# A change to a kernel

A Trainium2 kernel in raw Bass for eight cores. Each change is traced through the code before it is run; then its result is given, and at the end why.

## The inputs

From the reference program:

~~~python
D_MODEL = 1024
BATCH = 16
SEQ = 2048
DEPTH = 2
EPS = 1e-6
POOL_WINDOWS = (2, 4, 8, 16)
POOL_GROUPS = 4
POOL_DH = D_MODEL // 8
POOL_WIDTH = POOL_GROUPS * POOL_DH
CONV_WIDTH = D_MODEL // 2
CONV_K = 3
AB_IN = POOL_WIDTH + 3 * CONV_WIDTH
AB_OUT = POOL_WIDTH + CONV_WIDTH
SGU_CHUNK = 128
SGU_GROUPS = 4
SGU_DH = D_MODEL // 8
SGU_WIDTH = SGU_GROUPS * SGU_DH
SB_HEADS = 8
SB_DH = 64
SB_WIDTH = SB_HEADS * SB_DH
SB_BLOCK = 128
CD_IN = 2 * SGU_WIDTH + 3 * SB_WIDTH
CD_OUT = SGU_WIDTH + SB_WIDTH
D_FF = 4 * D_MODEL
N_AB = (DEPTH + 1) // 2
N_CD = DEPTH // 2
kernel_name = 'hybrid_pool_conv_sgu_stickbreak_trunk'
def setup_inputs(seed: int = 0) -> dict:
    key = jax.random.key(seed)
    ks = jax.random.split(key, 20)
    nrm = jax.random.normal
    f32 = jnp.float32
    res_scale = 1.0 / math.sqrt(2 * DEPTH)
    return {
        'x': nrm(ks[0], (BATCH, SEQ, D_MODEL), f32),
        'mix_norm_g': 1.0 + 0.01 * nrm(ks[1], (DEPTH, D_MODEL), f32),
        'mlp_norm_g': 1.0 + 0.01 * nrm(ks[2], (DEPTH, D_MODEL), f32),
        'ab_w_in': nrm(ks[3], (N_AB, D_MODEL, AB_IN), f32) * D_MODEL ** -0.5,
        'pool_w': nrm(ks[4], (N_AB, POOL_GROUPS, POOL_DH, POOL_DH), f32) * POOL_DH ** -0.5,
        'pool_scale': 1.0 + 0.02 * nrm(ks[5], (N_AB, POOL_GROUPS, POOL_DH), f32),
        'conv_w': nrm(ks[6], (N_AB, CONV_K, CONV_WIDTH), f32) * CONV_K ** -0.5,
        'conv_b': 0.01 * nrm(ks[7], (N_AB, CONV_WIDTH), f32),
        'ab_w_out': nrm(ks[8], (N_AB, AB_OUT, D_MODEL), f32) * AB_OUT ** -0.5 * res_scale,
        'cd_w_in': nrm(ks[9], (N_CD, D_MODEL, CD_IN), f32) * D_MODEL ** -0.5,
        'sgu_norm_g': 1.0 + 0.01 * nrm(ks[10], (N_CD, SGU_WIDTH), f32),
        'sgu_norm_b': 0.01 * nrm(ks[11], (N_CD, SGU_WIDTH), f32),
        'sgu_w': nrm(ks[12], (N_CD, SGU_GROUPS, SGU_CHUNK, SGU_CHUNK), f32) * SGU_CHUNK ** -0.5,
        'sgu_b': 1.0 + 0.01 * nrm(ks[13], (N_CD, SGU_GROUPS, SGU_CHUNK), f32),
        'cd_w_out': nrm(ks[14], (N_CD, CD_OUT, D_MODEL), f32) * CD_OUT ** -0.5 * res_scale,
        'mlp_w1': nrm(ks[15], (DEPTH, D_MODEL, D_FF), f32) * D_MODEL ** -0.5,
        'mlp_w2': nrm(ks[16], (DEPTH, D_FF, D_MODEL), f32) * D_FF ** -0.5 * res_scale,
        'final_norm_g': 1.0 + 0.01 * nrm(ks[17], (D_MODEL,), f32),
    }
~~~

## The kernel

This version passes the check below. Parts that the changes do not touch are left out, as marked.

~~~python
import contextlib
import collections
import numpy as np
import concourse.bass as bass
import concourse.mybir as mybir
from concourse.bass_utils import run_bass_kernel_spmd
F32 = mybir.dt.float32
BF16 = mybir.dt.bfloat16
AF = mybir.ActivationFunctionType
ALU = mybir.AluOpType
NCORES = 8
SEQ = 2048
D = 1024
NSEQ = 2
UT = 1024
TT = 512
EPS = 1e-6
RING = 10
NTMP = 3
NV = 5
NP = 3
NWQ = 3
NWK = 2
NCARRY = 16
PW = 514
AVB = 4
BANK0 = 5
NBANK = 3
STAGES = (("F", 0, 0), ("M", 0, 0), ("F", 0, 1), ("M", 0, 1), ("S", 0, 0), ("F", 1, 0), ("M", 1, 0),
          ("F", 1, 1), ("M", 1, 1), ("S", 0, 1), ("S", 1, 0), ("S", 1, 1))
LAST = len(STAGES) - 1
B_L0IN, B_L0OUT, B_MLP, B_U, B_VV, B_V, B_K, B_Q, B_L1OUT = 0, 16, (24, 116), 88, 92, 96, 100, 104, 108
NBLK = 180
SQ = ((slice(0, 2), slice(2, 4), 0), (slice(4, 6), slice(6, 8), 4),
      (slice(2, 4), slice(6, 8), 2), (slice(1, 4, 2), slice(5, 8, 2), 1))
SQ_AFTER = {4: (0,), 5: (1,), 6: (0, 2), 7: (1, 2)}
def _blk(W, col0):
    return np.ascontiguousarray(
        W[:, col0:col0 + 128].reshape(8, 128, 128).transpose(1, 0, 2)).reshape(128, 1024)
def _mov(W, col0):
    m = W[:, col0:col0 + 512].reshape(4, 2, 128, 512).transpose(0, 2, 1, 3)
    return [np.ascontiguousarray(m[i]).reshape(128, 1024) for i in range(4)]
def _prep_weights(inp):
# ... lines 44 to 51 left out
    def mlp_blocks(l):
        w1 = inp["mlp_w1"][l]
        w2 = inp["mlp_w2"][l]
        for q in range(2):
            for j in range(16):
                blocks.append(_blk(w1, (q * 16 + j) * 128))
            for c in range(8):
                for f in range(2):
                    r = q * 2048 + f * 1024
                    blocks.append(_blk(w2[r:r + 1024], c * 128))
# ... lines 62 to 76 left out
    def col(v, n):
        return v.reshape(n, 128).T
# ... lines 79 to 102 left out
    tril = np.tile((j <= k).astype(np.float32), (1, 4))
    sg = np.concatenate([wT, tril, np.tile(inp["sgu_b"][0].reshape(1, 512), (128, 1))],
                        axis=1).astype(np.float32)
    return dict(wblk=wblk, cf=cf, cb=cb, sg=sg)
class Group:
    def __init__(self, gid, n, k, m, ph, t, i, q, tick, nt, hf):
        self.gid, self.n, self.k, self.m, self.ph = gid, n, k, m, ph
        self.kind, self.s, self.u = STAGES[n]
        self.t, self.i, self.q, self.tick, self.nt, self.hf = t, i, q, tick, nt, hf
        self.bs = self.tn = -1
        self.wts = ()
def w2_order(n):
    first = [(c, t, None) for c in range(4) for t in range(2)] + [(c, 0, None) for c in range(4, 8)]
    if n != LAST:
        return first + [(c, 1, None) for c in range(4, 8)]
    return first + [(c, 1, hf) for hf in range(2) for c in range(4, 8)]
def groups():
    out = []
    tick = 0
    def put(n, k, m, ph, t, i, q=0, nt=1, hf=None):
        nonlocal tick
        out.append(Group(len(out), n, k, m, ph, t, i, q, tick, nt, hf))
        tick += nt
    for n, (kind, s, u) in enumerate(STAGES):
# ... lines 127 to 180 left out
def kept_use(b):
    if b >= B_L1OUT:
        return b % 2
    if b >= B_V:
        return 2
    if b >= B_U:
        return 0
    if b >= B_MLP[0]:
        return int(b % 4 == 0 or b >= B_U - 8)
    return int(b >= B_L0OUT or b < 8)
class Visit:
    def __init__(self, v, s, u, tq, a, c, r):
        self.v, self.s, self.u, self.tq, self.a, self.c, self.r = v, s, u, tq, a, c, r
        self.nch = u * 2 + tq + 1
        self.first, self.end = c == self.nch - 1, c == 0
        self.w = [(r + e + 1) * 128 if self.first else 512 for e in range(2)]
        self.tick = None
class Plan:
    def __init__(self):
# ... lines 200 to 202 left out
        for g in self.groups:
            self.by[(g.n, g.k)] = g
            self.start.setdefault(g.n, g.tick)
        self.end = self.groups[-1].tick + self.groups[-1].nt
        self.mm0 = {n: self.by[(n, 0 if STAGES[n][0] == "S" else 32)].tick for n in range(len(STAGES)) if STAGES[n][0] != "M"}
        self.weights()
        self.attention()
        self.aux()
        self.banks()
        self.spread()
    def tick_m(self, n, m):
        return self.by[(n, m + (32 if STAGES[n][0] == "F" else 0))].tick
    def gid_m(self, n, m):
        return self.by[(n, m + (32 if STAGES[n][0] == "F" else 0))].gid
    def weights(self):
        pos = 0
# ... lines 219 to 222 left out
        for g in self.groups:
            ws = []
            for b in blocks_of(g):
                key = (g.n, b)
                if key not in live:
# ... lines 228 to 230 left out
                    if use == kept_use(b):
                        self.seen[b] = pos
                    self.loads.append(dict(pos=pos, b=b, slot=pos % RING, first=g.gid, last=g.gid, fresh=use <= kept_use(b),
                                           keep=use == kept_use(b)))
                    pos += 1
                ws.append(live[key])
                self.loads[live[key]]["last"] = g.gid
            g.wts = tuple(ws)
        self.load_at = collections.defaultdict(list)
# ... lines 240 to 247 left out
    def attention(self):
        S = self.start
        spans = {(0, 0): (S[1] + 20, S[3] + 10), (0, 1): (S[3] + 20, S[6] + 5), (1, 0): (S[6] + 20, S[8] + 10), (1, 1): (S[8] + 20, S[11] - 12)}
        rate = np.ones(self.end + 64)
        for g in self.groups:
            if g.ph in ("u", "vv", "v", "k", "q"):
# ... lines 254 to 265 left out
        for (s, u), (a0, a1) in spans.items():
            vs = []
            for tq in range(2):
                for a in range(4):
                    for c in range(u * 2 + tq, -1, -1):
                        for r in (0, 2):
                            x = Visit(len(self.visits), s, u, tq, a, c, r)
                            self.visits.append(x)
                            vs.append(x)
# ... lines 275 to 282 left out
        for x in self.visits:
            self.qk_at[x.tick] = x
            if x.r == 2:
                self.av_at[x.tick + AVLAG] = x
        assert len(self.qk_at) == len(self.visits) and len(self.av_at) * 2 == len(self.visits)
        at = collections.defaultdict(list)
        self.sig_at, self.scan_at, self.cy_at, self.sub_at, self.tr_at = (collections.defaultdict(list) for i in range(5))
# ... lines 290 to 292 left out
                self.sig_at[x.tick - 1 + SIG * e].append(it)
                for h in range(2):
                    self.scan_at[x.tick + SCAN + 2 * e + h].append((x, e, h))
                self.cy_at[x.tick + CARRY + 2 * e].append(it)
                self.sub_at[x.tick + SUB + 2 * e].append(it)
                self.tr_at[x.tick + TURN + 2 * e].append(it)
    def carry(self, x, e):
        return (x.v * 2 + e) % NCARRY
    def before(self, x):
        return self.visits[x.v - 2]
    def aux(self):
        self.aux_at = collections.defaultdict(list)
        self.pb_at = collections.defaultdict(list)
        self.norm_at = {}
        for n, (kind, s, u) in enumerate(STAGES):
            T = self.start[n]
            if kind == "F":
                for p in range(8):
                    g = self.by[(n, 4 * p + 2)]
                    off = (3, 4, 5, 5)[3 - g.i]
                    self.pb_at[T + 4 * p + off].append(g)
                    self.aux_at[T + 4 * p + off + 4].append(("map", n, p))
            if kind == "M":
                for i in range(8):
                    self.aux_at[T + (10, 12, 14, 16, 18, 20, 22, 24)[i]].append(("sgu", n, i))
                continue
            self.norm_at[("r2", n, 0)] = self.tick_m(n, R2A)
            self.norm_at[("r2", n, 1)] = self.tick_m(n, R2B)
            if n != LAST:
                self.norm_at[("nrm", n, 0)] = self.tick_m(n, 109) + 1
                self.norm_at[("nrm", n, 1)] = self.start[n + 1] + (JOIN if (kind, STAGES[n + 1][0]) == ("S", "F") else 3)
            else:
                self.norm_at[("nrm", n, 0)] = self.tick_m(n, 111)
                self.norm_at[("half", n, 0)] = self.tick_m(n, 114)
                self.norm_at[("half", n, 1)] = self.end
                self.half_at = {self.tick_m(n, 114): (0, 0, 4), self.end: (0, 4, 8), self.end + 1: (1, 0, 8)}
        self.aux_at[self.tick_m(0, 8)].append(("bias",))
        self.norm_at[("x", 0, 1)] = 6
        self.pre = {}
        for n in (0, 2, 5):
            for t in range(2):
                b = self.mm0[n] + 16 + 60 * t
                self.pre[(n, t)] = b
                self.norm_at[("pre", n, t)] = b + 39
        for key, tick in self.norm_at.items():
            self.aux_at[tick].append(key)
        assert max(len(x) for x in self.aux_at.values()) <= 2
    def banks(self):
        self.aux_bs = {("warm",): 0, ("x", 0, 0): 1}
        bs, tn = 2, 0
        for g in self.groups:
            for tick in range(g.tick, g.tick + g.nt):
                for a in self.aux_at.get(tick, ()):
                    self.aux_bs[a] = bs
                    bs += 1
                if tick == g.tick:
                    g.bs = bs
                    bs += 1
            if g.ph in ("w1", "w2"):
                g.tn = tn
                tn += 1
        for a in self.aux_at.get(self.end, ()):
            self.aux_bs[a] = bs
            bs += 1
    def spread(self):
        tab = lambda: collections.defaultdict(list)
        self.sq_at, self.sum_at, self.tree_at, self.mul_at = tab(), tab(), tab(), tab()
        self.xl_at, self.hl_at, self.spill_at, self.out_at, self.ml_at, self.dsp_at = tab(), tab(), tab(), tab(), tab(), tab()
        for n, (kind, s, u) in enumerate(STAGES):
            if kind == "M":
                continue
            for t in range(2):
                for c in range(8):
                    a = self.tick_m(n, 4 + c + 8 * t)
                    self.sq_at[a].append(("r2", n, c, t))
                    if c % 2:
                        self.sum_at[a + 1].append(("r2", n, c // 2, t))
                    if c % 4 == 3:
                        self.tree_at[a + 1].append(("r2", n, c // 4, t))
            for i, (c, t, hf) in enumerate(w2_order(n)):
                if hf is not None:
                    continue
                g = self.by[(n, i + 96 + (32 if kind == "F" else 0))]
                e = g.tick + g.nt - 1
                self.sq_at[e + 1].append(("nrm", n, c, t))
                if c % 2:
                    self.sum_at[e + 1].append(("nrm", n, c // 2, t))
                if kind == "F":
                    self.spill_at[e + 2].append((n, c, t))
            for t in range(2):
                a = self.norm_at.get(("nrm", n, t))
                if a is None:
                    continue
                for c in range(8):
                    b = a + 1 + (c if n == 4 and t == 1 else c // 3)
                    self.mul_at[b].append((n, c, t))
                    if kind == "S":
                        self.out_at[b + 1].append((n, c, t))
        for c in range(8):
            self.sq_at[XSQ + c // 2].append(("x", 0, c, 1))
        for (n, t), b in self.pre.items():
            for c in range(8):
                self.xl_at[b + 3 * c].append((n, t, 0, c))
                self.sq_at[b + 3 * c + 4].append(("pre", n, c, t))
                if c % 2:
                    self.sum_at[b + 3 * c + 5].append(("pre", n, c // 2, t))
                if c % 4 == 3:
                    self.tree_at[b + 3 * c + 6].append(("pre", n, c // 4, t))
                self.xl_at[b + 36 + 3 * c].append((n, t, 1, c))
                self.mul_at[b + 43 + 3 * c].append(("pre", n, c, t))
        for n in (0, 2, 5, 7):
            for t in range(2):
                for c in range(8):
                    a = self.start[n + 2] - 4 + 2 * (t * 8 + c) if STAGES[n + 2][0] == "F" else self.start[n + 1] + HLOAD + t * 8 + c
                    self.hl_at[a].append((n + 2, c, t))
        for t in range(2):
            for c in range(8):
                self.hl_at[self.start[5] + 6 + 12 * t + c].append((5, c, t))
        for n in (10, 11):
            for t in range(2):
                a = self.norm_at[("nrm", n - 1, t)]
                for c in range(3):
                    self.hl_at[self.tick_m(n - 1, 100) if t == 0 else self.start[n] + 1 + c].append((n, c, t))
                for c in (3, 4):
                    self.hl_at[a + 1].append((n, c, t))
                for c in (5, 6, 7):
                    self.hl_at[a + 2 + c // 3].append((n, c, t))
        for n in (4, 9, 10, 11):
            for t in range(2):
                if n in (4, 9):
                    self.ml_at[self.start[n - 1] + 25 + 9 * t].append((n, t, None))
                    for a in range(4):
                        self.ml_at[self.start[n - 1] + 30 + 4 * t + a].append((n, t, a))
                else:
                    self.ml_at[self.tick_m(n - 1, 20 + 2 * t)].append((n, t, None))
                    for a in range(4):
                        s, u = STAGES[n][1:]
                        av = max(x.tick + AVLAG for x in self.visits if (x.s, x.u, x.a, x.tq) == (s, u, a, t))
                        self.ml_at[max(self.tick_m(n - 1, 24 + 4 * t + a), av + 5)].append((n, t, a))
        self.ao = {}
        for x in self.visits:
            if x.end and x.r == 2:
                self.ao[(x.s, x.u, x.a, x.tq)] = len(self.ao)
                self.dsp_at[x.tick + AVLAG + 1].append(x)
def relu_engine(g):
    return "dve" if g.q == 0 and g.m in (22, 23) else "act"
def square_engine(g):
    return "act" if relu_engine(g) == "act" and (g.i % 2 == 0 or not 16 <= g.m < 32) else "pool"
def add_engine(g):
    return "dve" if g.hf is not None or g.q == 1 and g.i == 7 else "pool"
RATE_IN = 0.3
RATE_OUT = 0.6
RATE_M = 0.6
RATE_IN2 = 0.3
JOIN0 = 108
JOIN1 = 10
GAP = 5
AVLAG = 15
SIG = 0
JOIN = 6
R2A = 26
R2B = 27
KEEP = 2
RELOAD = 0
HLOAD = 8
SCAN = -1
CARRY = 1
SUB = 1
TURN = 3
WARM = 48
XSQ = 1
NEXT_F = {0: 2, 2: 5, 5: 7}
class Quiet:
    def then_inc(self, sem, step):
        return self
    def put(self, *a, **k):
        return self
    matmul = activation = tensor_tensor = tensor_scalar = scalar_tensor_tensor = tensor_tensor_scan = put
    tensor_copy = memset = bn_stats = bn_aggr = dma_start = dma_start_transpose = put
class Lane:
    def __init__(self, marks, eng):
        self.marks, self.eng, self.passed = marks, eng, {}
        self.do = Quiet() if eng is None else eng
    def wait_ge(self, name, value):
        if self.eng is not None and self.passed.get(name, 0) < value:
            self.passed[name] = value
            self.eng.wait_ge(self.marks.sems[name], value)
class Marks:
    def __init__(self):
        self.at, self.count, self.sems = {}, {}, {}
    def inc(self, name, *keys, step=1):
        self.count[name] = self.count.get(name, 0) + step
        for key in keys:
            self.at[key] = (name, self.count[name])
        return self.sems.get(name), step
    def land(self, name, *keys):
        return self.inc(name, *keys, step=16)
    def due(self, *key):
        return self.at.get(key, ("", 0)) if not self.sems else self.at[key]
    def restart(self, sems):
        self.count, self.sems = {}, sems
class Trunk:
    def __init__(self):
        nc = self.nc = bass.Bass("TRN2", target_bir_lowering=False, dynamic_dma_scratch_size=4096)
        self.P = Plan()
        self.marks = Marks()
        self.xT = nc.dram_tensor("xT", [NSEQ, D, SEQ], F32, kind="ExternalInput").ap()
        self.wblk = nc.dram_tensor("wblk", [NBLK, 128, 1024], F32, kind="ExternalInput").ap()
        self.cf_d = nc.dram_tensor("cf", [128, 144], F32, kind="ExternalInput").ap()
        self.cb_d = nc.dram_tensor("cb", [128, 640], F32, kind="ExternalInput").ap()
        self.sg_d = nc.dram_tensor("sg", [128, 1536], F32, kind="ExternalInput").ap()
        self.oT = nc.dram_tensor("oT", [NSEQ, D, SEQ], F32, kind="ExternalOutput").ap()
        self.hsp = nc.dram_tensor("hsp", [NSEQ, D, SEQ], F32, kind="Internal").ap()
        self.wbf = nc.dram_tensor("wbf", [NBLK, 128, 1024], BF16, kind="Internal").ap()
        self.csp = nc.dram_tensor("csp", [NSEQ, 4, 128, SEQ], BF16, kind="Internal").ap()
        self.dspl = nc.dram_tensor("dspl", [NSEQ, 4, 128, SEQ], BF16, kind="Internal").ap()
# ... lines 509 to 511 left out
    def sb(self, name, shape, dt, off=None):
        n = 1
        for s in shape[1:]:
            n *= s
        nbytes = (n * (4 if dt == F32 else 2) + 31) // 32 * 32
        if off is None:
            off = self.off
            self.off += nbytes
            assert self.off <= self.lim, (name, self.off)
            return self.nc.alloc_sbuf_tensor_at(name, list(shape), dt, offset=off)
        assert off + nbytes <= self.lim, (name, off + nbytes)
        return self.nc.alloc_sbuf_tensor_at(name, list(shape), dt, offset=off), off + nbytes
    def alloc(self):
# ... lines 525 to 551 left out
        self.Pr = sb("P", [128, NP, 2, PW], F32)
# ... lines 553 to 561 left out
        for i in range(2):
# ... lines 563 to 569 left out
            self.PB.append(t)
            t, o = sb("ps%d" % i, [128, 528], F32, o)
            self.PS.append(t)
        o = o0
# ... lines 574 to 579 left out
        self.ps = [nc.alloc_psum_tensor("ps%d" % i, [128, 1024], F32) for i in range(4)]
        self.ones = self.cb[:, 0:128]
        self.zeros = self.cb[:, 128:640]
    def bank(self, bs):
        i = BANK0 + bs % NBANK
        return self.ps[i // 2][:, (i % 2) * 512:(i % 2) * 512 + 512]
    def gcol(self, j):
        return self.cf[:, j:j + 1]
    @staticmethod
    def ts(t):
        return slice(t * TT, (t + 1) * TT)
    @staticmethod
    def gs(u, t):
        return slice(u * UT + t * TT, u * UT + (t + 1) * TT)
    def last_mm(self, n, t=1):
        P = self.P
        if STAGES[n][0] == "M":
            return ("mm", P.by[(n, 39 if t else 38)].gid)
        return ("mm", P.gid_m(n, 111) if t else P.gid_m(n, 107))
    def before_pair(self, n, p):
        P = self.P
        g = P.by[(n, 4 * p)]
        if g.t == 1:
            return next((n, q) for q in range(8) if (P.by[(n, 4 * q)].i, P.by[(n, 4 * q)].t) == (g.i, 0))
        if g.u == 0:
            return None
        m = next(m for m in range(n - 1, -1, -1) if STAGES[m] == ("F", g.s, 0))
        return next((m, q) for q in range(8) if (P.by[(m, 4 * q)].i, P.by[(m, 4 * q)].t) == (g.i, 1))
    def ff(self, j):
        return (self.mix, j) if j < 8 else (self.ffB, j - 8)
    def sq_rows(self, kind):
        return {"r2": (self.ffB, self.ffBf), "nrm": (self.X2, self.X2f), "half": (self.X2, self.X2f),
                "pre": (self.X1, self.X1f), "x": (self.X1, self.X1f)}[kind]
    def ms_of(self, kind, t):
        return self.ms[:, {"r2": t, "nrm": 2, "pre": 3, "x": 2 + t, "half": 2 + t}[kind], :]
    def staged(self, n, c, t):
        if n in (10, 11) and c < 3:
            return self.stg[:, c, :].rearrange("p (a n) -> p a n", a=2)
        if n in (10, 11) and c < 5:
            r = 4 + 2 * (c - 3)
            return self.X2f[:, r:r + 2, t * 256:(t + 1) * 256]
        return self.h[:, c, self.ts(t)].rearrange("p (a n) -> p a n", a=2)
    def out_buf(self, n, c, t):
        if n + 1 < len(STAGES) and STAGES[n + 1][0] == "F":
            if c % 2:
                return self.stg[:, (4 * t + c // 2) % 3, :].rearrange("p (a n) -> p a n", a=2)
            return self.X2f[:, c:c + 2, t * 256:(t + 1) * 256]
        if c % 2 == 0:
            return self.mixf[:, c:c + 2, t * 256:(t + 1) * 256]
        return self.ffBf[:, c - 1:c + 1, t * 256:(t + 1) * 256]
    def half_buf(self, c, hf):
        F = self.mixf if c < 4 else self.ffBf
        return F[:, 2 * (c % 4):2 * (c % 4) + 2, 256 + hf * 128:384 + hf * 128]
    def tensor_program(self, pe):
        P, due, inc = self.P, self.marks.due, self.marks.inc
        pe.wait_ge(*due("ones"))
        pe.wait_ge(*due("zeros"))
        for i in range(WARM):
            pe.do.matmul(self.bank(0), lhsT=self.ones, rhs=self.zeros, start=True, stop=True, skip_group_check=True)
        for i in range(4):
            pe.wait_ge(*due("sum", "x", 0, i, 0))
            ins = pe.do.matmul(self.bank(1), lhsT=self.ones, rhs=self.X1[:, SQ[i][2], 0:TT], start=i == 0, stop=i == 3, skip_group_check=True)
        ins.then_inc(*inc("pe_small", ("small", ("x", 0, 0))))
        for g in P.groups:
            for tick in range(g.tick, g.tick + g.nt):
                for a in P.aux_at.get(tick, ()):
                    self.pe_small(pe, a)
                if tick in P.av_at:
                    self.pe_value(pe, P.av_at[tick])
                if tick in P.qk_at:
                    self.pe_logits(pe, P.qk_at[tick])
                self.pe_main(pe, g, tick - g.tick)
        for a in P.aux_at.get(P.end, ()):
            self.pe_small(pe, a)
    def pe_main(self, pe, g, half):
        P, due, inc = self.P, self.marks.due, self.marks.inc
        ts = self.ts(g.t)
        out = self.bank(g.bs)
        if half == 0 and g.bs > 3:
            pe.wait_ge(*due("free", g.bs - 3))
        fine = None
        src = self.X2
        if g.ph in ("xb", "gc", "pa", "gb"):
            src = self.X1
            if g.n == 0:
                if g.q in (0, 2) and g.ph == "xb":
                    fine = [("x", 0, c, g.t) for c in range(8)]
            else:
                pe.wait_ge(*due("x1", g.n, 7, g.t))
        elif g.ph == "out":
            src = self.X1 if g.n in (10, 11) else self.mix
            if g.kind == "F":
                for i in range(3, -1, -1):
                    pe.wait_ge(*due("conv", g.n, i, g.t))
                    pe.wait_ge(*due("pool", g.n, i, g.t))
            else:
                pe.wait_ge(*due("c_in", g.n, g.t))
                for a in range(4):
                    pe.wait_ge(*due("d_in", g.n, g.t, a))
        elif g.ph == "w1":
            pe.wait_ge(*due("x2", g.n, 7, g.t))
        elif g.ph == "w2":
            for j in range(15, -1, -1):
                pe.wait_ge(*due("ff", g.n, g.q, j, g.t))
        elif g.ph == "u" and g.i == 0:
            fine = [("xm", g.n, c, g.t) for c in range(8)]
        if g.ph == "w2" and g.hf is not None:
            ts = slice(TT + g.hf * 256, TT + g.hf * 256 + 256)
            out = out[:, 0:256]
        halves = (half,) if g.nt == 2 else range(len(g.wts)) if g.ph == "w2" else (0,)
        nf = 2 if g.ph == "w2" else 1
        for f in halves:
            for w in g.wts if g.ph in ("vv", "v") else (g.wts[f],):
                pe.wait_ge(*due("ring", w))
            for k in range(8):
                if fine is not None:
                    pe.wait_ge(*due(*fine[k]))
                if g.ph in ("vv", "v"):
                    n = g.i
                    lhsT = self.X2[:, k, n * 128:(n + 1) * 128]
                    rhs = self.ring[:, g.wts[k // 2] % RING, (k % 2) * 512:(k % 2) * 512 + 512]
                else:
                    lhsT = self.ring[:, g.wts[f] % RING, k * 128:(k + 1) * 128]
                    rhs = (src if g.ph != "w2" else (self.mix, self.ffB)[f])[:, k, ts]
                ins = pe.do.matmul(out, lhsT=lhsT, rhs=rhs, start=f == 0 and k == 0, stop=f == nf - 1 and k == 7, skip_group_check=True)
        if half == g.nt - 1:
            ins.then_inc(*inc("pe_main", ("mm", g.gid)))
    def pe_small(self, pe, a):
        P, due, inc = self.P, self.marks.due, self.marks.inc
        bs = P.aux_bs[a]
        out = self.bank(bs)
        if bs > 3:
            pe.wait_ge(*due("free", bs - 3))
        if a[0] == "map":
            g = P.by[(a[1], 4 * a[2] + 2)]
            pg = 3 - g.i
            pe.wait_ge(*due("diff", g.n, g.q))
            ins = pe.do.matmul(out, lhsT=self.cb[:, 768 + pg * 128:896 + pg * 128], rhs=self.PB[g.q % 2][:], start=True, stop=True, skip_group_check=True)
        elif a[0] == "sgu":
            pe.wait_ge(*due("vn", a[1], a[2]))
            pe.wait_ge(*due("wmt"))
            for g in range(4):
                gs = slice(g * 128, (g + 1) * 128)
                ins = pe.do.matmul(out[:, gs], lhsT=self.vn[a[2] % NV][:, gs], rhs=self.wmt[:, gs], start=True, stop=True, skip_group_check=True)
        elif a[0] == "bias":
            pe.wait_ge(*due("wmt"))
            ins = pe.do.matmul(out, lhsT=self.ones, rhs=self.wmt[:], start=True, stop=True, skip_group_check=True)
        else:
            kind, n, t = a
            cols = self.ts(t) if kind != "half" else slice(TT + t * 256, TT + t * 256 + 256)
            if kind == "half":
                out = out[:, 0:256]
            X = self.sq_rows(kind)[0]
            rows = (0, 2) if kind in ("r2", "pre") else (0, 4, 2, 1)
            for i, r in enumerate(rows):
                if kind in ("r2", "pre"):
                    pe.wait_ge(*due("tree", kind, n, i, t))
                elif kind == "half" and i < 2:
                    pe.wait_ge(*due("sum", "nrm", n, i, 1))
                else:
                    pe.wait_ge(*due("sum", kind, n, i, t))
                ins = pe.do.matmul(out, lhsT=self.ones, rhs=X[:, r, cols], start=i == 0, stop=i == len(rows) - 1, skip_group_check=True)
        ins.then_inc(*inc("pe_small", ("small", a)))
    def pe_logits(self, pe, x):
# ... lines 744 to 748 left out
        for e in range(2):
            il = x.tq * 4 + x.r + e
            for h in range(2):
                hp = slice(h * 64, (h + 1) * 64)
                ins = pe.do.matmul(self.ps[e][:, h * 512:h * 512 + x.w[e]], lhsT=self.qT[hp, x.a, il * 128:(il + 1) * 128],
                                rhs=self.kT[hp, x.a, x.c * 512:x.c * 512 + x.w[e]], start=True, stop=True, skip_group_check=True)
        ins.then_inc(*inc("pe_logits", ("logits", x.v)))
    def pe_value(self, pe, x):
        due, inc = self.marks.due, self.marks.inc
        G = x.v // 2
# ... lines 759 to 764 left out
        i = AVB
        av = self.ps[i // 2][:, (i % 2) * 512:(i % 2) * 512 + 512]
        for j in range(4):
            q0 = j * 128 if x.first else 0
            for h in range(2):
                ins = pe.do.matmul(av[h * 64:(h + 1) * 64, q0:512],
                                lhsT=self.V[:, x.c * 4 + j, x.a * 128 + h * 64:x.a * 128 + (h + 1) * 64],
                                rhs=self.Wk[:, G % NWK, j * 2 + h, q0:512], start=x.first and j == 0, stop=x.end and j == 3, skip_group_check=True)
        ins.then_inc(*inc("pe_value", ("value", G)))
    def ao_before(self, x):
        return self.P.ao[(x.s, x.u, x.a, x.tq)] - 1
    def scalar_program(self, act):
        P, due, inc = self.P, self.marks.due, self.marks.inc
        act.wait_ge(*due("cf"))
        act.do.activation(out=self.rtmp[:, 0, 0:1], in_=self.cf[:, 72:73], func=AF.Ln).then_inc(*inc("act_warm", ("act_warm",)))
# ... lines 780 to 782 left out
        for g in P.groups:
            for tick in range(g.tick, g.tick + g.nt):
                if tick == g.tick + g.nt - 1:
                    self.act_main(act, g)
                self.act_beside(act, tick)
        for tick in range(P.end, P.end + 10):
            self.act_beside(act, tick)
    def act_main(self, act, g):
        P, due, inc = self.P, self.marks.due, self.marks.inc
        ts = self.ts(g.t)
        ps = self.bank(g.bs)
        prev = STAGES[g.n - 1][0] if g.n else ""
        if g.ph == "xb":
            if g.q >= 2:
                act.wait_ge(*due("conv_set", g.n, g.q - 2))
            elif g.n:
                act.wait_ge(*due("gated", g.n - 1, 7) if prev == "M" else due(*self.last_mm(g.n - 1)))
            act.wait_ge(*due("mm", g.gid))
            act.do.activation(out=self.CY[g.q % 2][:], in_=ps, func=AF.Copy).then_inc(
                *inc("act_free", ("free", g.bs), ("y0", g.n, g.q)))
        elif g.ph == "pa":
# ... lines 804 to 807 left out
            if g.q >= 2:
                act.wait_ge(*due("small", ("map", g.n, g.q - 2)))
            act.wait_ge(*due("mm", g.gid))
            act.do.activation(out=self.PA[p][:, 16:528], in_=ps, func=AF.Copy).then_inc(
                *inc("act_free", ("free", g.bs), ("pa", g.n, g.q)))
        elif g.ph == "out":
# ... lines 814 to 823 left out
        elif g.ph == "w1" and relu_engine(g) == "act":
            b = g.tn % NTMP
            if g.tn >= NTMP:
                act.wait_ge(*due("tmp", g.tn - NTMP))
            act.wait_ge(*due("mm", g.gid))
            act.do.activation(out=self.tmp[:, b, :], in_=ps, func=AF.Relu).then_inc(*inc("act_free", ("free", g.bs)))
            if square_engine(g) == "act":
                F, r = self.ff(g.i)
# ... lines 832 to 845 left out
        elif g.ph == "u":
            act.wait_ge(*due(*self.last_mm(g.n - 1)))
            act.wait_ge(*due("mm", g.gid))
            act.do.activation(out=self.mix[:, g.i, ts], in_=ps, func=AF.Gelu).then_inc(
                *inc("act_free", ("free", g.bs), ("u", g.n, g.i, g.t)))
        elif g.ph == "vv":
            if g.i >= NV:
                act.wait_ge(*due("gated", g.n, g.i - NV))
            act.wait_ge(*due(*self.last_mm(g.n - 1)))
            act.wait_ge(*due("mm", g.gid))
            act.do.activation(out=self.vt[g.i % NV][:], in_=ps, func=AF.Gelu).then_inc(
                *inc("act_free", ("free", g.bs), ("vt", g.n, g.i)))
        elif g.ph == "v":
            if g.n == 1:
                act.wait_ge(*due("sbias"))
            elif g.s == 1:
                act.wait_ge(*due("value", max(x.v for x in P.visits if x.s == 0) // 2))
            act.wait_ge(*due("mm", g.gid))
            act.do.activation(out=self.V[:, g.u * 8 + g.i, :], in_=ps, func=AF.Copy).then_inc(
                *inc("act_free", ("free", g.bs), ("V", g.s, g.u * 8 + g.i)))
        elif g.ph == "k":
            if g.s == 1:
                act.wait_ge(*due("logits", max(x.v for x in P.visits if x.s == 0)))
            act.wait_ge(*due("mm", g.gid))
            act.do.activation(out=self.kT[:, g.i, self.gs(g.u, g.t)], in_=ps, func=AF.Copy).then_inc(
                *inc("act_free", ("free", g.bs), ("kT", g.s, g.i, g.u * 2 + g.t)))
        elif g.ph == "q":
            if g.n > 1:
                act.wait_ge(*due("logits", max(x.v for x in P.visits if (x.s, x.u) < (g.s, g.u))))
            act.wait_ge(*due("mm", g.gid))
            act.do.activation(out=self.qT[:, g.i, ts], in_=ps, func=AF.Copy).then_inc(
                *inc("act_free", ("free", g.bs), ("qT", g.s, g.u, g.i, g.t)))
    def ff_room(self, eng, g):
        due = self.marks.due
        if g.q == 1:
            eng.wait_ge(*due("mm", self.P.gid_m(g.n, 62 + g.t)))
        elif g.i >= 8:
            eng.wait_ge(*due("small", ("r2", g.n, g.t)))
        elif g.n in (10, 11):
            eng.wait_ge(*due("stored", g.n - 1, g.i - g.i % 2, g.t))
        else:
            eng.wait_ge(*due("mm", self.P.gid_m(g.n, 7 + 8 * g.t)))
    def act_square(self, act, key):
        due, inc = self.marks.due, self.marks.inc
        kind, n, c, t = key
        i, odd = c // 2, c % 2
        P = self.P
# ... lines 893 to 898 left out
        elif kind == "pre":
            src = self.stg[:, (t * 16 + c) % 3, :]
            act.wait_ge(*due("mm", P.by[(n, 31)].gid))
            act.wait_ge(*due("stg", n, t, 0, c))
        elif kind == "r2":
# ... lines 904 to 915 left out
        act.do.activation(out=Xf[:, SQ[i][odd], t * 256:(t + 1) * 256], in_=src.rearrange("p (a n) -> p a n", a=2),
                       func=AF.Square).then_inc(*inc("act_square", ("sq", kind, n, c, t)))
    def act_norm(self, act, key):
        due, inc = self.marks.due, self.marks.inc
        kind, n, t = key
        P = self.P
        cols = slice(0, 256) if kind == "half" else slice(0, TT)
        ps = self.bank(P.aux_bs[key])[:, cols]
# ... lines 924 to 927 left out
        elif kind in ("nrm", "pre", "half") and key in self.norm_prev:
            act.wait_ge(*due(*self.norm_prev[key]))
        act.wait_ge(*due("small", key))
        act.do.activation(out=m, in_=ps, func=AF.Ln, scale=1.0 / D, bias=self.gcol(60)).then_inc(
            *inc("act_free", ("free", P.aux_bs[key]), ("ln", key)))
        act.wait_ge(*due("ln", key))
        act.do.activation(out=m, in_=m, func=AF.Exp, scale=-1.0 if kind == "r2" else -0.5).then_inc(*inc("act_ms", ("ms", key)))
    def act_beside(self, act, tick):
        P, due, inc = self.P, self.marks.due, self.marks.inc
# ... lines 937 to 969 left out
    def mix_room(self, eng, g):
        due = self.marks.due
        if g.n == 0:
            return
        if STAGES[g.n - 1][0] == "M":
            eng.wait_ge(*due("c_out", g.n - 1, g.t))
        else:
            eng.wait_ge(*due(*self.last_mm(g.n - 1)))
    def vector_program(self, dve):
        P, due, inc = self.P, self.marks.due, self.marks.inc
        dve.do.memset(self.ones, 1.0).then_inc(*inc("dve_const", ("ones",)))
        dve.do.memset(self.zeros, 0.0).then_inc(*inc("dve_const", ("zeros",)))
        for i in range(4):
            self.square_sum(dve, "dve_sum", ("x", 0, i, 0))
# ... lines 984 to 993 left out
    def first_norm(self, dve, c, t):
        due, inc = self.marks.due, self.marks.inc
        dve.wait_ge(*due("ms", ("x", 0, t)))
        dve.wait_ge(*due("small", ("x", 0, t)))
        dve.do.scalar_tensor_tensor(out=self.X1[:, c, self.ts(t)], in0=self.h[:, c, self.ts(t)], scalar=self.gcol(c),
                                 in1=self.ms_of("x", t), op0=ALU.mult, op1=ALU.mult).then_inc(*inc("dve_x", ("x", 0, c, t)))
    def square_sum(self, eng, name, key):
        due, inc = self.marks.due, self.marks.inc
        kind, n, i, t = key
        X, Xf = self.sq_rows(kind)
        hs = slice(t * 256, (t + 1) * 256)
        eng.wait_ge(*due("sq", kind, n, 2 * i, t))
        eng.wait_ge(*due("sq", kind, n, 2 * i + 1, t))
        eng.do.tensor_tensor(out=X[:, SQ[i][2], self.ts(t)].rearrange("p (a n) -> p a n", a=2), in0=Xf[:, SQ[i][0], hs],
                          in1=Xf[:, SQ[i][1], hs], op=ALU.add).then_inc(*inc(name, ("sum", kind, n, i, t)))
    def dve_main(self, dve, g):
        P, due, inc = self.P, self.marks.due, self.marks.inc
        ts = self.ts(g.t)
        ps = self.bank(g.bs)
        p = g.q % 2
        if g.ph == "gc":
# ... lines 1015 to 1018 left out
            dve.wait_ge(*due("y0", g.n, g.q))
            dve.wait_ge(*due("mm", g.gid))
            dve.do.tensor_tensor(out=self.CC[p][:, 2:514], in0=ps, in1=self.CY[p][:], op=ALU.mult).then_inc(
                *inc("dve_free", ("free", g.bs), ("cc", g.n, g.q)))
        elif g.ph == "pa":
# ... lines 1024 to 1028 left out
        elif g.ph == "gb":
            self.mix_room(dve, g)
            dve.wait_ge(*due("y3", g.n, g.q))
            dve.wait_ge(*due("mm", g.gid))
            dve.do.tensor_tensor(out=self.mix[:, 4 + g.i, ts], in0=ps, in1=self.CY[p][:], op=ALU.mult).then_inc(
                *inc("dve_free", ("free", g.bs), ("conv", g.n, g.i, g.t), ("conv_set", g.n, g.q)))
        elif g.ph == "out":
            dve.wait_ge(*due("h_in", g.n, g.i, g.t))
            dve.wait_ge(*due("mm", g.gid))
            dve.do.tensor_tensor(out=self.h[:, g.i, ts].rearrange("p (a n) -> p a n", a=2),
                              in0=ps.rearrange("p (a n) -> p a n", a=2), in1=self.staged(g.n, g.i, g.t),
                              op=ALU.add).then_inc(*inc("dve_free", ("free", g.bs)))
        elif g.ph == "w1" and relu_engine(g) == "dve":
            if g.tn >= NTMP:
                dve.wait_ge(*due("tmp", g.tn - NTMP))
            dve.wait_ge(*due("mm", g.gid))
            dve.do.tensor_scalar(out=self.tmp[:, g.tn % NTMP, :], in0=ps, scalar1=0.0, scalar2=None, op0=ALU.max).then_inc(
                *inc("dve_free", ("free", g.bs)))
        elif g.ph == "w2":
# ... lines 1048 to 1050 left out
            dve.wait_ge(*due("ms", ("r2", g.n, g.t)))
            dve.wait_ge(*due("mm", g.gid))
            dve.do.tensor_tensor(out=m, in0=ps[:, 0:cols.stop - cols.start], in1=self.ms[:, g.t, cols], op=ALU.mult).then_inc(
                *inc("dve_free", ("free", g.bs)))
            if add_engine(g) == "dve":
# ... lines 1056 to 1077 left out
        eng.do.tensor_tensor(out=h, in0=m, in1=h, op=ALU.add).then_inc(
            *inc(name, ("tmp", g.tn), (("h1", "h2")[g.q], g.n, g.i, g.t if g.hf is None else 2 + g.hf)))
    def dve_beside(self, dve, tick):
        P, due, inc = self.P, self.marks.due, self.marks.inc
# ... lines 1082 to 1115 left out
        if tick in P.half_at:
            hf, c0, c1 = P.half_at[tick]
            for c in range(c0, c1):
                dve.wait_ge(*due("ms", ("half", LAST, hf)))
                dve.wait_ge(*due("mm", P.groups[-1].gid - 4 + 4 * hf))
                dve.do.scalar_tensor_tensor(out=self.half_buf(c, hf), scalar=self.gcol(32 + c), op0=ALU.mult,
                                         in0=self.h[:, c, TT + hf * 256:TT + hf * 256 + 256].rearrange("p (a n) -> p a n", a=2),
# ... lines 1123 to 1135 left out
        P, due, inc = self.P, self.marks.due, self.marks.inc
# ... lines 1137 to 1157 left out
        dve.do.tensor_tensor_scan(out=pr[:, h, 0:w][:, ::-1], data0=self.ps[e][:, h * 512:h * 512 + w][:, ::-1],
                               data1=low[:, ::-1], initial=init, op0=ALU.mult, op1=ALU.max).then_inc(
            *inc("dve_scan", ("scan", x.v, e, h)))
    def dve_gating(self, dve, tick):
        P, due, inc = self.P, self.marks.due, self.marks.inc
# ... lines 1163 to 1205 left out
        P, due, inc, land = self.P, self.marks.due, self.marks.inc, self.marks.land
# ... lines 1207 to 1222 left out
    def load_fresh(self, pool, x):
        land = self.marks.land
        pool.do.dma_start(out=self.ring[:, x["slot"], :], in_=self.wblk[x["b"]]).then_inc(
            *land("dma_fresh%d" % x["slot"], ("ring", x["pos"])))
    def pool_main(self, pool, g):
        P, due, inc = self.P, self.marks.due, self.marks.inc
# ... lines 1229 to 1249 left out
    def pool_edge(self, pool, g):
        due, inc = self.marks.due, self.marks.inc
        old = self.before_pair(g.n, g.q)
        C = self.CC[g.q % 2]
# ... lines 1254 to 1272 left out
        pool.do.tensor_copy(out=self.haloC[:, g.i, :], in_=self.CC[p][:, 512:514]).then_inc(*inc("pool_halo", ("halo_out", g.n, g.q)))
# ... lines 1274 to 1282 left out
        pool.do.tensor_copy(out=self.haloA[:, pg, :], in_=A[:, 512:528]).then_inc(*inc("pool_halo", ("edge_out", g.n, g.q)))
# ... lines 1284 to 1302 left out
    def pool_beside(self, pool, tick):
        P, due, inc = self.P, self.marks.due, self.marks.inc
# ... lines 1305 to 1334 left out
        for kind, n, i, t in P.tree_at.get(tick, ()):
            X = self.sq_rows(kind)[0]
# ... lines 1337 to 1342 left out
    def sync_program(self, sp):
        P, due, land = self.P, self.marks.due, self.marks.land
        sp.do.dma_start(out=self.cf[:], in_=self.cf_d).then_inc(*land("dma_cf", ("cf",)))
# ... lines 1346 to 1350 left out
        for g in P.groups:
            for tick in range(g.tick, g.tick + g.nt):
                self.sp_beside(sp, tick)
            self.sp_weights(sp, g)
        for tick in range(P.end, P.end + 10):
            self.sp_beside(sp, tick)
        for key in self.results:
            sp.wait_ge(*due(*key))
    def load_h(self, sp, n, c, t):
        kind, s, u = STAGES[n]
        src = (self.xT if kind == "F" else self.hsp)[s, c * 128:(c + 1) * 128, self.gs(u, t)]
        sp.do.dma_start(out=self.staged(n, c, t), in_=src.rearrange("p (a n) -> p a n", a=2)).then_inc(
            *self.marks.land("dma_h%d_%d" % (c, t), ("h_in", n, c, t)))
    def sp_weights(self, sp, g):
        P, due, land = self.P, self.marks.due, self.marks.land
        for x in P.keep_at.get(g.gid, ()):
            sp.wait_ge(*due("ring", x["pos"]))
            sp.do.dma_start(out=self.wbf[x["b"]], in_=self.ring[:, x["slot"], :]).then_inc(
                *land("dma_keep%d" % x["slot"], ("kept", x["pos"])))
        for x in P.load_at.get(g.gid, ()):
            if not x["fresh"]:
                sp.wait_ge(*due("mm", P.loads[x["pos"] - RING]["last"]))
# ... lines 1373 to 1377 left out
    def sp_beside(self, sp, tick):
        P, due, land = self.P, self.marks.due, self.marks.land
# ... lines 1380 to 1393 left out
        for n, c, t in P.out_at.get(tick, ()):
            kind, s, u = STAGES[n]
            sp.wait_ge(*due("result", n, c, t))
            sp.do.dma_start(out=self.oT[s, c * 128:(c + 1) * 128, self.gs(u, t)].rearrange("p (a n) -> p a n", a=2),
                         in_=self.out_buf(n, c, t)).then_inc(*land("dma_out%d_%d" % (c, t), ("stored", n, c, t)))
        for n, c, t in P.hl_at.get(tick, ()):
            kind, s, u = STAGES[n]
            if STAGES[n - 1][0] == "M":
# ... lines 1402 to 1422 left out
        for n, t, way, c in P.xl_at.get(tick, ()):
# ... lines 1424 to 1434 left out
            sp.do.dma_start(out=self.stg[:, k % 3, :], in_=self.xT[s, c * 128:(c + 1) * 128, self.gs(u, t)]).then_inc(
                *land("dma_stg%d" % (k % 3), ("stg", n, t, way, c)))
        m = self.c_tick.get(tick)
        if m is not None:
            n, t = m
# ... lines 1440 to 1444 left out
        for n, t, a in P.ml_at.get(tick, ()):
            kind, s, u = STAGES[n]
            X = self.X1 if n in (10, 11) else self.mix
            if n in (4, 9):
                sp.wait_ge(*due(*self.last_mm(n - 2)))
            elif n == 10:
                sp.wait_ge(*due("mm", P.by[(7, 31)].gid))
            else:
                sp.wait_ge(*due("mm", P.gid_m(10, 7 + 8 * t)))
            if a is None:
                cm = next(k for k in range(len(STAGES)) if STAGES[k] == ("M", s, u))
                sp.wait_ge(*due("c_out", cm, t))
                sp.do.dma_start(out=X[:, 0:4, self.ts(t)], in_=self.csp[s, :, :, self.gs(u, t)].rearrange("g p n -> p g n")).then_inc(
                    *land("dma_cin%d" % t, ("c_in", n, t)))
            else:
                sp.wait_ge(*due("ao_out", P.ao[(s, u, a, t)]))
                sp.do.dma_start(out=X[:, 4 + a, self.ts(t)], in_=self.dspl[s, a, :, self.gs(u, t)]).then_inc(
                    *land("dma_din%d_%d" % (a, t), ("d_in", n, t, a)))
        if tick in P.half_at:
            hf, c0, c1 = P.half_at[tick]
            kind, s, u = STAGES[LAST]
            for c in range(c0, c1):
                sp.wait_ge(*due("result_half", c, hf))
                sp.do.dma_start(out=self.oT[s, c * 128:(c + 1) * 128, u * UT + TT + hf * 256:u * UT + TT + hf * 256 + 256].rearrange("p (a n) -> p a n", a=2),
                             in_=self.half_buf(c, hf)).then_inc(*land("dma_half%d_%d" % (c, hf), ("stored_half", c, hf)))
        if tick == 1:
            sp.do.dma_start(out=self.sgst[:], in_=self.sg_d).then_inc(*land("dma_sg", ("sg",)))
    def spill_of(self, n):
        kind, s, u = STAGES[n]
        return (next(k for k in range(len(STAGES)) if STAGES[k] == ("F", s, u)),)
    def tables(self):
        P = self.P
        self.vv_of = {g.tick: g for g in P.groups if g.ph == "vv"}
        self.bias_tick = next(t for t, xs in P.aux_at.items() if ("bias",) in xs)
        self.c_tick = {P.start[n] + 19 + 8 * t: (n, t) for n in range(len(STAGES)) if STAGES[n][0] == "M" for t in range(2)}
        self.norm_prev = {("nrm", 0, 0): ("x", 0, 7, 0), ("pre", 0, 0): ("x", 0, 7, 1), ("half", LAST, 0): ("result", LAST, 7, 0)}
        order = [k for k in sorted(P.norm_at, key=P.norm_at.get) if k[0] == "nrm"]
        for a, b in zip(order, order[1:]):
            self.norm_prev[b] = ("xm", a[1] + 1, 7, a[2]) if STAGES[a[1]][0] == "F" else ("result", a[1], 7, a[2])
        order = [k for k in sorted(P.norm_at, key=P.norm_at.get) if k[0] == "pre"]
        for a, b in zip(order, order[1:]):
            self.norm_prev[b] = ("x1", NEXT_F[a[1]], 7, a[2])
        self.results = [("stored", n, c, t) for n, (kind, s, u) in enumerate(STAGES) if kind == "S" for c in range(8) for t in range(2)
                        if (n, t) != (LAST, 1)] + [("stored_half", c, hf) for c in range(8) for hf in range(2)]
    def build(self):
        nc, marks = self.nc, self.marks
        self.tables()
        programs = (self.tensor_program, self.scalar_program, self.vector_program, self.gpsimd_program, self.sync_program)
        for program in programs:
            program(Lane(marks, None))
        names = list(marks.count)
        with contextlib.ExitStack() as st:
            marks.restart({name: st.enter_context(nc.semaphore(name)) for name in names})
            block = st.enter_context(nc.Block())
            block.tensor(lambda eng: self.tensor_program(Lane(marks, eng)))
            block.scalar(lambda eng: self.scalar_program(Lane(marks, eng)))
            block.vector(lambda eng: self.vector_program(Lane(marks, eng)))
            block.gpsimd(lambda eng: self.gpsimd_program(Lane(marks, eng)))
            block.sync(lambda eng: self.sync_program(Lane(marks, eng)))
        return nc
_CACHE = {}
# ... lines 1506 to 1523 left out
~~~

## The check

Each version is built for the chip and then run in the instruction-level simulator with its race detector on. The run must end, and the outputs must be finite and agree with the reference within bounds. A version can fail by a data race, a semaphore race, a deadlock, NaN or inf, wrong values, a read of memory that it has not written, or a refusal by the build. The simulator fills memory that was never written with NaN and refuses most reads of bytes that still belong to an earlier tile.

## Change 1, to the kernel above

~~~diff
--- before.py
+++ after.py
@@ -314,7 +314,7 @@
                     self.aux_at[T + 4 * p + off + 4].append(("map", n, p))
             if kind == "M":
                 for i in range(8):
-                    self.aux_at[T + (10, 12, 14, 16, 18, 20, 22, 24)[i]].append(("sgu", n, i))
+                    self.aux_at[T + (10, 12, 14, 16, 19, 21, 23, 25)[i]].append(("sgu", n, i))
                 continue
             self.norm_at[("r2", n, 0)] = self.tick_m(n, R2A)
             self.norm_at[("r2", n, 1)] = self.tick_m(n, R2B)
@@ -325,7 +325,7 @@
                 self.norm_at[("nrm", n, 0)] = self.tick_m(n, 111)
                 self.norm_at[("half", n, 0)] = self.tick_m(n, 114)
                 self.norm_at[("half", n, 1)] = self.end
-                self.half_at = {self.tick_m(n, 114): (0, 0, 4), self.end: (0, 4, 8), self.end + 1: (1, 0, 8)}
+                self.half_at = {self.end: (0, 0, 8), self.end + 1: (1, 0, 8)}
         self.aux_at[self.tick_m(0, 8)].append(("bias",))
         self.norm_at[("x", 0, 1)] = 6
         self.pre = {}
@@ -384,7 +384,7 @@
                 if a is None:
                     continue
                 for c in range(8):
-                    b = a + 1 + (c if n == 4 and t == 1 else c // 3)
+                    b = a + 1 + (c if n == 4 and t == 1 else c // (MULS[t] if kind == "S" and n != LAST else 3))
                     self.mul_at[b].append((n, c, t))
                     if kind == "S":
                         self.out_at[b + 1].append((n, c, t))
@@ -414,9 +414,9 @@
                 for c in range(3):
                     self.hl_at[self.tick_m(n - 1, 100) if t == 0 else self.start[n] + 1 + c].append((n, c, t))
                 for c in (3, 4):
-                    self.hl_at[a + 1].append((n, c, t))
+                    self.hl_at[a + 2].append((n, c, t))
                 for c in (5, 6, 7):
-                    self.hl_at[a + 2 + c // 3].append((n, c, t))
+                    self.hl_at[a + 2 + c // MULS[t]].append((n, c, t))
         for n in (4, 9, 10, 11):
             for t in range(2):
                 if n in (4, 9):
@@ -460,7 +460,11 @@
 SUB = 1
 TURN = 3
 WARM = 48
+FILL0 = 10
+FILLX = 2
+FILLW = 3
 XSQ = 1
+MULS = (3, 3)
 NEXT_F = {0: 2, 2: 5, 5: 7}
 class Quiet:
     def then_inc(self, sem, step):
@@ -640,6 +644,7 @@
             pe.wait_ge(*due("sum", "x", 0, i, 0))
             ins = pe.do.matmul(self.bank(1), lhsT=self.ones, rhs=self.X1[:, SQ[i][2], 0:TT], start=i == 0, stop=i == 3, skip_group_check=True)
         ins.then_inc(*inc("pe_small", ("small", ("x", 0, 0))))
+        self.pe_fill(pe, FILL0)
         for g in P.groups:
             for tick in range(g.tick, g.tick + g.nt):
                 for a in P.aux_at.get(tick, ()):
@@ -651,6 +656,9 @@
                 self.pe_main(pe, g, tick - g.tick)
         for a in P.aux_at.get(P.end, ()):
             self.pe_small(pe, a)
+    def pe_fill(self, pe, n):
+        for i in range(n):
+            pe.do.matmul(self.bank(0), lhsT=self.ones, rhs=self.zeros, start=True, stop=True, skip_group_check=True)
     def pe_main(self, pe, g, half):
         P, due, inc = self.P, self.marks.due, self.marks.inc
         ts = self.ts(g.t)
@@ -689,11 +697,15 @@
         halves = (half,) if g.nt == 2 else range(len(g.wts)) if g.ph == "w2" else (0,)
         nf = 2 if g.ph == "w2" else 1
         for f in halves:
+            if 0 < g.gid < 4:
+                self.pe_fill(pe, FILLW)
             for w in g.wts if g.ph in ("vv", "v") else (g.wts[f],):
                 pe.wait_ge(*due("ring", w))
             for k in range(8):
                 if fine is not None:
                     pe.wait_ge(*due(*fine[k]))
+                    if g.gid == 0:
+                        self.pe_fill(pe, FILLX)
                 if g.ph in ("vv", "v"):
                     n = g.i
                     lhsT = self.X2[:, k, n * 128:(n + 1) * 128]
@@ -1476,7 +1488,7 @@
         P = self.P
         self.vv_of = {g.tick: g for g in P.groups if g.ph == "vv"}
         self.bias_tick = next(t for t, xs in P.aux_at.items() if ("bias",) in xs)
-        self.c_tick = {P.start[n] + 19 + 8 * t: (n, t) for n in range(len(STAGES)) if STAGES[n][0] == "M" for t in range(2)}
+        self.c_tick = {P.start[n] + 19 + 9 * t: (n, t) for n in range(len(STAGES)) if STAGES[n][0] == "M" for t in range(2)}
         self.norm_prev = {("nrm", 0, 0): ("x", 0, 7, 0), ("pre", 0, 0): ("x", 0, 7, 1), ("half", LAST, 0): ("result", LAST, 7, 0)}
         order = [k for k in sorted(P.norm_at, key=P.norm_at.get) if k[0] == "nrm"]
         for a, b in zip(order, order[1:]):
~~~

### Trace

1. The hunks in the order of the diff.
 - `aux`: the `sgu` offsets for i = 4..7 go from 18, 20, 22, 24 to 19, 21, 23, 25. This shifts auxiliary matmul ticks and the `bs` numbers of stage M.
 - `half_at`: the entry at `tick_m(n, 114)` goes away and the one at `self.end` becomes `(0, 0, 8)`. It touches `half_buf`, `result_half` and `stored_half`.
 - `spread`, `mul_at`: the divisor becomes `MULS[t]` for kind S other than LAST, else 3.
 - `spread`, `hl_at` for n = 10, 11: c = 3, 4 move from `a + 1` to `a + 2`, and the divisor for c = 5, 6, 7 becomes `MULS[t]`.
 - Constants: `FILL0 = 10`, `FILLX = 2`, `FILLW = 3`, `MULS = (3, 3)`.
 - `tensor_program`: `pe_fill(pe, FILL0)` is added after the first small sum; `pe_fill` writes `self.bank(0)`.
 - `pe_main`: three fills before the ring waits of groups 1, 2, 3, and two fills after each fine wait of group 0.
 - `tables`: `c_tick` for t = 1 moves from start + 27 to start + 28.

2. The `sgu` ticks. For each M stage, i = 0..7 now run at T + 10, 12, 14, 16, 19, 21, 23, 25, still increasing. `banks()` assigns numbers by walking the same ticks, so `pe_small` and the numbering agree. Could the bound `<= 2` per tick break? One `sgu` per tick is added, and the neighbouring `nrm` entries fall at the starts of stages. The exact positions depend on `groups`, partly left out, so the printed lines show no collision. The gating that reads these banks is in `dve_gating`, left out. The `vn` and `gated` waits are keyed by index rather than tick. Nothing printed breaks here.

3. `half_at`. Does every half result still get made and stored? Before, hf 0 was c 0..3 and then 4..7; now it is c 0..7 at `end`, and hf 1 is c 0..7 at `end + 1`. The sync program runs `sp_beside` through `P.end + 9` and so reaches both ticks. The vector line waits on `("ms", ("half", LAST, hf))` and on `P.groups[-1].gid - 4 + 4 * hf`; the producing auxiliaries stay at `tick_m(n, 114)` and `end`. All 16 `stored_half` keys of `results` are still produced. The vector loop's own range is left out, but `end + 1` was already in the table. Closed.

4. `MULS`. With both entries 3, `c // MULS[t]` equals `c // 3` for every c, in both places. The only real move is c = 3, 4 to `a + 2`. `out_at` puts the stores of c = 0..2 at `a + 2` and of 3..5 at `a + 3`. In `sp_beside` the store loop precedes the load loop, and the load waits are partly left out. The loads for 3 and 4 become later; `h_in` is waited for by key on the vector engine, so lateness alone loses no ordering.

5. `c_tick`. For M, t = 1 goes to start + 28, after the last `sgu` at start + 25. `mix_room` and the `c_in` loads wait on `("c_out", ...)` by key. The body is left out; the shift is later, in step with the later gating.

6. `pe_fill` operands. `self.ones` is `cb[:, 0:128]` and `self.zeros` is `cb[:, 128:640]`, giving a [128, 512] output of one bank; the warm-up loop issues the same form after waiting on `ones` and `zeros`. Legal. `bank(0)` is `i = 5 + 0 % 3 = 5`, the second half of `ps[2]`.

7. Who else owns physical bank 5? Every `bs` with `bs % 3 == 0`: 0, 3, 6 and so on. `banks()` starts at `bs = 2`. Auxiliaries at ticks 0..3: `("x", 0, 1)` is at 6, the earliest `map` is at 0 + 5 + 4 = 9, `bias` is at the tick of m = 8 in stage 0 after 32 other groups, and the `pre`, `r2` and `nrm` entries are later. So none falls at ticks 0..3, and groups 0, 1, 2, 3 get bs 2, 3, 4, 5, hence banks 7, 5, 6, 7.

8. Fill `FILL0` and `FILLX`. At `FILL0` bank 5 holds only warm-up output with no reader. During group 0 the accumulation runs in bank 7, while the two fills per k go to bank 5. Could a `start=True` fill wipe the accumulation bits of group 0? The Trainium skill's PSUM page says that such a matmul clears bits over the bank it writes, for the quadrants written, and only that bank. Bank 7 is unaffected. Closed.

9. Fill at gid 1. `g.bs = 3`, so `g.bs > 3` is false and no free wait occurs. Three fills write bank 5, then group 1 writes bank 5 with `start` at k = 0. Both are TensorE writes in issue order, and the page states that matmuls complete in program order. Group 1's values overwrite the zeros. Closed; after its last matmul it increments `("mm", 1)`.

10. Fill at gid 2. `g.bs = 4`, so the wait is `due("free", 1)`, the release of the first small sum by the activation engine. Then `if 0 < g.gid < 4` issues three fills to bank 5, before the ring wait. Is group 1's result in bank 5 already evacuated? Its release is `("free", 3)`, given by whichever engine drains group 1 after waiting on `("mm", 1)`. The first PE wait on `("free", 3)` comes at `bs = 6`, group 4, outside the filled range. `("free", 1)` comes from the `Ln` of `("x", 0, 0)`, which must finish before the `x` rows exist for group 0, and so before group 1. It says nothing of the later read. A stage-0 group in `("xb", "gc", "pa", "gb")` takes no further wait before the fill beyond the free wait. So the fill stands directly behind group 1's last matmul, while the drain can only begin on that matmul's semaphore.

11. Effect of step 10. The fill writes all 512 columns of bank 5 on all partitions, zeros times ones, while another engine reads the same bank. No semaphore connects the fill with that read. The PSUM page states that a TensorE write and a VectorE or ScalarE read in one bank and quadrant at once collide. Whichever order results, group 1's values may turn to zero, but the race is present on every schedule.

12. Fill at gid 3. `bs = 5` waits on `("free", 2)`, the drain of group 0; again not 3. The ring wait of group 2 concerns weight loads, not the drain of group 1. The same unordered pair recurs.

13. Weighing. The retimed ticks, half stores and loads show no fault in the printed lines. The unordered write of bank 5 against the drain of group 1 is certain and early. Zeroed products would reach the output as wrong values, but only at the end, after the race detector has seen the pair. The forecast is a data race in PSUM, first met at the fills before group 2.

Verdict before the run: it fails with a data race (chance of passing: 4 in 100).

### Result

The version failed with a data race.

~~~text
PsumBankConflict: PSUM bank conflict (core 0): DVE READ(ps2) and the earlier PE WRITE(ps2) both use PSUM bank 5, partitions 0-31, and nothing orders them: the earlier instruction is PE instruction #111 and engine DVE is only synchronized with PE instructions through #97.
Prior Instruction I-225 :  PE Matmult out=[dt.float32@ps2_set+512:[[1024, 128], [1, 512]]] in=[dt.bfloat16@cbs_59_set+128:[[1280, 128], [1, 512]], dt.bfloat16@cbs_59_set:[[1280, 128], [1, 128]]] start_tensor_calc=True stop_tensor_calc=True tile_size=(128, 128) tile_position=(0, 0) 
Current Instruction I-21226 : DVE TensorTensor out=[dt.float32@cc0_74_set+2:[[514, 128], [1, 512]]] in=[dt.float32@ps2_set+512:[[1024, 128], [1, 512]], dt.float32@cy0_73_set:[[512, 128], [1, 512]]] op=AluOpType.mult  update:S[dve_free]++1
~~~

## Trying a fix

Step 12 found it, with step 10's pair: PE #111 is the third fill before group 3 in bank 5, which DVE reads into `cc0`; DVE's wait reaches #97, group 1's last matmul. Each fill needs a bank its own group already holds: `g.bs`, behind its free wait.

~~~diff
--- before.py
+++ after.py
@@ -657,7 +657,7 @@
         for a in P.aux_at.get(P.end, ()):
             self.pe_small(pe, a)
-    def pe_fill(self, pe, n):
+    def pe_fill(self, pe, n, bs=0):
         for i in range(n):
-            pe.do.matmul(self.bank(0), lhsT=self.ones, rhs=self.zeros, start=True, stop=True, skip_group_check=True)
+            pe.do.matmul(self.bank(bs), lhsT=self.ones, rhs=self.zeros, start=True, stop=True, skip_group_check=True)
     def pe_main(self, pe, g, half):
         P, due, inc = self.P, self.marks.due, self.marks.inc
@@ -699,5 +699,5 @@
         for f in halves:
             if 0 < g.gid < 4:
-                self.pe_fill(pe, FILLW)
+                self.pe_fill(pe, FILLW, g.bs)
             for w in g.wts if g.ph in ("vv", "v") else (g.wts[f],):
                 pe.wait_ge(*due("ring", w))
~~~

Groups 1, 2 and 3 fill banks 5, 6 and 7. Groups 2 and 3 have waited for `free` 1 and 2 by then, and bank 5 has no reader before group 1. Each group's first matmul starts afresh over the zeros. The fills of group 0 stay in bank 5, away from its sum in bank 7. No count changes. The remaining risk is a second fault in the retimed gating or loads, whose bodies are partly left out. Chance of passing: 88 in 100.

The patched version passed the check.

The run confirms that the bank of the fills was the fault; the patched version was not run on a chip. It cures the fault: fills and group now share one bank in PE order; for groups 2 and 3 the earlier drain is already awaited, and for group 1 there is none. No fill is given up. "Each fill needs a bank its own group already holds" is too wide: group 0's fills stay in bank 5, safely. A wait on `("free", 3)` before the later fills would also do.

## Why change 1 failed

The deciding rule, from the message and the Trainium skill's page on PSUM, is that two engines may not use one bank and quadrant unordered. The page says such a collision raises an error and returns wrong data. A chip is exposed to harm (not run). Before the change, a later group's matmuls entered a bank only behind the `("free", bs - 3)` wait for its last holder; the warm-up matmuls ran before any holder existed.

The trace in hindsight. Step 10 decided it. Step 12 found the recurrence at group 3, which is the pair printed; step 13's "first met at the fills before group 2" is not that pair, although those fills are equally unordered.

Step 7's "after 32 other groups" is loose: `tick_m(0, 8)` is the group with k = 8 + 32 = 40, so 40 groups come before it if the left-out lines put them in the order of k; the conclusion stands. Step 11's "Whichever order results" is too wide: group 1's values turn to zero only where a fill lands before the read; the race is there either way.

The result settles that DVE drains group 1. Steps 2 to 5 rested partly on left-out lines; the patched version passes with those hunks unchanged, which clears them together, and in the simulator only.

To carry over. When dummy matmuls are added among real groups that rotate over PSUM banks, work out the physical bank they write and look for a wait on the drain of the group last held there; a bank that was free during warm-up need not be free later.
